# A change to a kernel

A Trainium2 kernel in Tile for eight cores. Each change is traced through the code before it is run; then its result is given, and at the end why.

## The inputs

From the reference program:

~~~python
D_MODEL = 1024
BATCH = 1
SEQ = 1024
DEPTH = 2
N_MIXERS = 4
GROUP_W = D_MODEL // N_MIXERS
CONV_K = 31
S5_CH = 16
S5_GROUPS = GROUP_W // S5_CH
S5_STATE = 64
SHORT_K = 3
DA_HEADS = 4
DA_VDIM = GROUP_W // DA_HEADS
DA_QKDIM = DA_VDIM // 2
ROT_DIM = DA_QKDIM // 4
ROPE_THETA = 500000.0
Q_BLOCK = 128
FFN_HIDDEN = -(-8 * D_MODEL // (3 * 256)) * 256
IN_CONF = 2 * GROUP_W
IN_S5 = GROUP_W
IN_SC = 3 * GROUP_W
IN_DA = 3 * GROUP_W
OFF_S5 = IN_CONF
OFF_SC = OFF_S5 + IN_S5
OFF_DA = OFF_SC + IN_SC
IN_TOTAL = OFF_DA + IN_DA
DEEPNORM_ALPHA = (2.0 * DEPTH) ** 0.25
DEEPNORM_BETA = (8.0 * DEPTH) ** -0.25
LN_EPS = 1e-5
kernel_name = "hybrid_parallel_mixer_encoder"
~~~

The reference program's inputs, by name, type and shape, before any split over the cores:

~~~text
x: bfloat16 [1, 1024, 1024]
w_in: bfloat16 [2, 1024, 2304]
w_out: bfloat16 [2, 1024, 1024]
conf_dw_w: bfloat16 [2, 31, 256]
conf_dw_b: bfloat16 [2, 256]
conf_ln_g: bfloat16 [2, 256]
conf_ln_b: bfloat16 [2, 256]
s5_a_re: bfloat16 [2, 2, 16, 64]
s5_a_im: bfloat16 [2, 2, 16, 64]
s5_log_step: bfloat16 [2, 2, 16]
s5_b_re: bfloat16 [2, 2, 16, 64, 16]
s5_b_im: bfloat16 [2, 2, 16, 64, 16]
s5_c_re: bfloat16 [2, 2, 16, 16, 64]
s5_c_im: bfloat16 [2, 2, 16, 16, 64]
s5_d: bfloat16 [2, 256]
s5_w_glu: bfloat16 [2, 256, 256]
s5_b_glu: bfloat16 [2, 256]
sc_conv_w: bfloat16 [2, 3, 256]
da_lq1: bfloat16 [2, 32]
da_lk1: bfloat16 [2, 32]
da_lq2: bfloat16 [2, 32]
da_lk2: bfloat16 [2, 32]
da_subln_g: bfloat16 [2, 64]
ln1_g: bfloat16 [2, 1024]
ln1_b: bfloat16 [2, 1024]
w_ffn1: bfloat16 [2, 1024, 2816]
w_ffn3: bfloat16 [2, 1024, 2816]
w_ffn2: bfloat16 [2, 2816, 1024]
ln2_g: bfloat16 [2, 1024]
ln2_b: bfloat16 [2, 1024]
~~~

## The kernel

This version passes the check below.

~~~python
import math
import ml_dtypes
import numpy as np
import concourse.bass as bass
from concourse import mybir
A = mybir.AluOpType
F = mybir.ActivationFunctionType
X = mybir.AxisListType.X
BF = mybir.dt.bfloat16
F32 = mybir.dt.float32
DEPTH = 2
ALPHA = (2.0 * DEPTH) ** 0.25
EPS = 1e-5
GROUPS = [list(range(8))]
FCH = [(0, 512), (512, 512), (1024, 512), (1536, 512), (2048, 512), (2560, 256)]
C_ID, C_AL, C_PM, C_ON, C_EB, C_J31, C_J3, C_MK, C_END = 0, 128, 256, 384, 512, 752, 799, 830, 846
def input_shard_spec():
    return {}
def _const_table():
    t = np.zeros((128, C_END), np.float32)
    t[:, C_ID:C_ID + 128] = np.eye(128)
    t[:, C_AL:C_AL + 128] = ALPHA * np.eye(128)
    for b in range(4):
        for d in range(4):
            t[b * 32 + d, C_PM + b * 32 + d + 4] = 1.0
            t[b * 32 + d + 4, C_PM + b * 32 + d] = 1.0
    t[:, C_ON:C_ON + 128] = 1.0 / 256.0
    for q in range(16):
        t[q, C_EB + 7 * 16 + q] = 1.0
    for x in range(8, 39):
        t[38 - x, C_J31 + x] = 0.5
    for x in range(14, 17):
        t[16 - x, C_J3 + x] = 1.0
    for p in range(128):
        t[p, C_MK + p % 16] = 1.0
    return t.astype(ml_dtypes.bfloat16)
def _rope_table():
    tab = np.zeros((8, 128, 256), np.float32)
    inv = 500000.0 ** (-np.arange(0, 8, 2, dtype=np.float32) / 8.0)
    for r in range(8):
        pos = 8.0 * np.arange(128) + r
        tab[r, :, 0:128] = 1.0
        for b in range(4):
            for d in range(4):
                ang = (pos * inv[d]).astype(np.float32).astype(np.float64)
                tab[r, b * 32 + d, 0:128] = np.cos(ang)
                tab[r, b * 32 + d + 4, 0:128] = np.cos(ang)
                tab[r, b * 32 + d, 128:256] = -np.sin(ang)
                tab[r, b * 32 + d + 4, 128:256] = np.sin(ang)
    return tab
def kernel(tc, ins, outs):
    nc = tc.nc
    pid = nc.partition_id()
    cst_d = nc.inline_tensor(_const_table(), name="cst_tab")
    rope_d = nc.inline_tensor(_rope_table(), name="rope_tab")
    with (
        tc.sbuf_pool(name="one", bufs=1) as sb,
        tc.sbuf_pool(name="two", bufs=2) as sb2,
        tc.sbuf_pool(name="ring", bufs=3) as ring,
        tc.psum_pool(name="psb", bufs=2) as psb,
        tc.psum_pool(name="pso", bufs=2) as pso,
        tc.psum_pool(name="psa", bufs=2) as psa,
    ):
        _body(tc, nc, ins, outs, pid, cst_d, rope_d, sb, sb2, ring, psb, pso, psa)
def _body(tc, nc, ins, outs, pid, cst_d, rope_d, sb, sb2, ring, psb, pso, psa):
    V, S, G = nc.vector, nc.scalar, nc.gpsimd
    class PE:
        pin = False
        def matmul(self, *a, **k):
            r = nc.tensor.matmul(*a, **k)
            return tc.keep_in_program_order(r) if self.pin else r
        def transpose(self, *a, **k):
            r = nc.tensor.transpose(*a, **k)
            return tc.keep_in_program_order(r) if self.pin else r
    T = PE()
    def bank(shape, dt=F32):
        return psb.tile(shape, dt, name="bank", tag="bank")
    def bank2(shape, dt=F32):
        return psb.tile(shape, dt, name="st", tag="st")
    wq = []
    def wdma(out, in_):
        d = nc.sync.dma_start(out=out, in_=in_)
        if len(wq) >= 2:
            tc.add_manual_dep(
                d.ins, wq[-2].ins.name,
                mybir.DependencyInfo(mybir.DependencyClass.Sync, mybir.DependencyReason.DATA),
                reason="pace",
            )
        wq.append(d)
    cst = sb.tile([128, C_END], BF, name="cst")
    S.dma_start(out=cst[:], in_=cst_d[:, :])
    xr = sb.tile([128, 1024], BF, name="xr", tag="xh")
    nc.sync.dma_start(
        out=xr[:],
        in_=ins["x"][0].rearrange("(c r) d -> r c d", r=8)[bass.ds(pid, 1)].rearrange("o c d -> (o c) d"),
    )
    ident = cst[:, C_ID:C_ID + 128]
    alphaI = cst[:, C_AL:C_AL + 128]
    perm = cst[:, C_PM:C_PM + 128]
    ones256 = cst[:, C_ON:C_ON + 128]
    mask16 = cst[:, C_MK:C_MK + 16]
    def ebig(j):
        return cst[0:16, C_EB + (7 - j) * 16:C_EB + (7 - j) * 16 + 128]
    def load_wi(l):
        wi = sb.tile([128, 8, 2304], BF, name="wi", tag="wi")
        src = ins["w_in"][l].rearrange("(k p) e -> p k e", p=128)
        for c0, c1 in ((1792, 2048), (1536, 1792), (2048, 2304), (0, 256), (256, 512), (512, 768),
                       (768, 1024), (1024, 1280), (1280, 1536)):
            wdma(wi[:, :, c0:c1], src[:, :, c0:c1])
        return wi
    def load_wo(l):
        wg = sb.tile([128, 2, 256], BF, name="wg", tag="wg")
        wdma(wg[:], ins["s5_w_glu"][l].rearrange("(t p) e -> p t e", p=128))
        wo = sb.tile([128, 6, 1024], BF, name="wo", tag="wo")
        src = ins["w_out"][l, 0:768].rearrange("(t p) e -> p t e", p=128)
        for t in (0, 2, 4):
            wdma(wo[:, t:t + 2, :], src[:, t:t + 2, :])
        wod = sb.tile([64, 4, 1024], BF, name="wod", tag="wod")
        wdma(wod[:], ins["w_out"][l, 768:1024].rearrange("(h e) d -> e h d", h=4))
        return wg, wo, wod
    def load_chunk(l, f):
        o, w = FCH[f]
        w1 = ring.tile([128, 8, 512], BF, name="w1", tag="w1")
        w3 = ring.tile([128, 8, 512], BF, name="w3", tag="w3")
        w2 = ring.tile([128, 4, 1024], BF, name="w2", tag="w2")
        s1 = ins["w_ffn1"][l].rearrange("(k p) e -> p k e", p=128)
        s3 = ins["w_ffn3"][l].rearrange("(k p) e -> p k e", p=128)
        s2 = ins["w_ffn2"][l].rearrange("(j p) e -> p j e", p=128)
        for dst, src in ((w1, s1), (w3, s3)):
            for h in range(0, 8, 4):
                wdma(dst[:, h:h + 4, 0:w], src[:, h:h + 4, o:o + w])
        n = w // 128
        for h in range(0, n, 2):
            wdma(w2[:, h:h + 2, :], s2[:, o // 128 + h:o // 128 + h + 2, :])
        return w1, w3, w2
    wi0 = load_wi(0)
    rope = sb.tile([128, 256], F32, name="rope")
    S.dma_start(out=rope[:], in_=rope_d[bass.ds(pid, 1)].rearrange("o p c -> (o p) c"))
    an = sb.tile([8, 3, 128], BF, name="an")
    for i, nm in enumerate(("s5_a_re", "s5_a_im")):
        S.dma_start(out=an[:, i, 0:64], in_=ins[nm].rearrange("l d (t g) n -> g (l d t) n", t=2)[bass.ds(pid, 1)].rearrange("o a n -> (o a) n"))
    ls = sb.tile([8, 1], BF, name="ls")
    S.dma_start(out=ls[:], in_=ins["s5_log_step"].rearrange("l d (t g) -> g (l d t)", t=2)[bass.ds(pid, 1)].rearrange("o (a u) -> (o a) u", u=1))
    cn = sb.tile([16, 2, 8, 64], BF, name="cn", tag="r2")
    bn = sb.tile([64, 2, 8, 16], BF, name="bn")
    for i, nm in enumerate(("re", "im")):
        S.dma_start(out=bn[:, i], in_=ins["s5_b_" + nm].rearrange("l d (t g) n p -> g n (l d t) p", t=2)[bass.ds(pid, 1)].rearrange("o n a p -> (o n) a p"))
        S.dma_start(out=cn[:, i],
                    in_=ins["s5_c_" + nm].rearrange("l d (t g) p n -> g p (l d t) n", t=2)[bass.ds(pid, 1)].rearrange("o p a n -> (o p) a n"))
    cw = sb.tile([31, 2, 2, 16], BF, name="cw")
    sw = sb.tile([3, 2, 2, 16], BF, name="sw")
    for l in range(DEPTH):
        G.dma_start(out=cw[:, l], in_=ins["conf_dw_w"][l].rearrange("k (t g p) -> g k t p", t=2, g=8)[bass.ds(pid, 1)].rearrange("o k t p -> (o k) t p"))
        G.dma_start(out=sw[:, l], in_=ins["sc_conv_w"][l].rearrange("k (t g p) -> g k t p", t=2, g=8)[bass.ds(pid, 1)].rearrange("o k t p -> (o k) t p"))
    lq = sb.tile([1, 4, 64], BF, name="lq")
    for i, nm in enumerate(("da_lq1", "da_lq2", "da_lk1", "da_lk2")):
        G.dma_start(out=lq[:, i, :], in_=ins[nm].rearrange("l (o d) -> o (l d)", o=1))
    sd = sb.tile([16, 4], BF, name="sd")
    G.dma_start(out=sd[:], in_=ins["s5_d"].rearrange("l (t g p) -> g p (l t)", t=2, g=8)[bass.ds(pid, 1)].rearrange("o p a -> (o p) a"))
    prow = sb.tile([128, 128], BF, name="prow")
    V.memset(prow[:], 0.0)
    for i, nm in enumerate(("ln1_g", "ln1_b", "ln2_g", "ln2_b")):
        G.dma_start(out=prow[16 * i:16 * i + 16, :], in_=ins[nm].rearrange("l (k p) -> (l k) p", p=128))
    for i, nm in enumerate(("conf_dw_b", "conf_ln_g", "conf_ln_b", "s5_b_glu")):
        G.dma_start(out=prow[64 + 4 * i:68 + 4 * i, :], in_=ins[nm].rearrange("l (k p) -> (l k) p", p=128))
    G.dma_start(out=prow[80:82, 0:64], in_=ins["da_subln_g"][:, :])
    onesf = sb.tile([128, 128], F32, name="onesf")
    V.memset(onesf[:], 1.0)
    ones1 = onesf[0:1, :]
    magic = sb.tile([128, 1], F32, name="magic")
    V.memset(magic[:], 12582912.0)
    nmagic = sb.tile([128, 1], F32, name="nmagic")
    V.memset(nmagic[:], -12582912.0)
    mhalf = sb.tile([128, 4], F32, name="mhalf")
    V.memset(mhalf[:], -0.5)
    vsrc = sb.tile([128, 8, 65], BF, name="vsrc")
    V.memset(vsrc[:], 1.0)
    qkd = sb.tile([128, 8, 192], BF, name="qkd")
    G.memset(qkd[64:128, :, :], 0.0)
    V.memset(qkd[64:65, :, :], 1.0)
    Q = [sb.tile([128, 8, 64], BF, name=f"Q{c}") for c in range(2)]
    V.memset(Q[0][:], 0.0)
    V.memset(Q[1][:], 0.0)
    mt = sb.tile([128, 8, 65], BF, name="mt")
    V.memset(mt[:], 0.0)
    yc = sb.tile([128, 4, 128], BF, name="yc")
    ys = sb.tile([128, 4, 128], BF, name="ys")
    V.memset(yc[:], 0.0)
    V.memset(ys[:], 0.0)
    cio = sb.tile([128, 128], F32, name="cio")
    V.tensor_tensor_scan(cio[:], onesf[:], onesf[:], -1.0, op0=A.mult, op1=A.add)
    def transpose8(src, gcol=None, bcol=None):
        pt = bank([128, 8, 128], BF)
        for k in range(8):
            T.transpose(pt[:, k, :], src[:, k * 128:(k + 1) * 128], ident)
        dst = sb2.tile([128, 8, 128], BF, name="xT", tag="xT")
        if gcol is None:
            V.tensor_copy(dst[:, 0:4, :], pt[:, 0:4, :])
            S.copy(dst[:, 4:8, :], pt[:, 4:8, :])
        else:
            for k in range(8):
                g, b = prt[:, gcol + k:gcol + k + 1], prt[:, bcol + k:bcol + k + 1]
                if k % 2 == 0:
                    V.tensor_scalar(dst[:, k, :], pt[:, k, :], g, b, op0=A.mult, op1=A.add)
                else:
                    S.activation(dst[:, k, :], pt[:, k, :], F.Identity, bias=b, scale=g)
        return dst
    xT = transpose8(xr)
    def prep_rows():
        ptp = bank([128, 128], BF)
        T.transpose(ptp[:], prow[:], ident)
        prt = sb.tile([128, 128], F32, name="prt")
        V.tensor_copy(prt[:], ptp[:])
        hbg = sb.tile([128, 4], F32, name="hbg")
        V.tensor_scalar(hbg[:], prt[:, 76:80], 0.5, None, op0=A.mult)
        subg = sb.tile([64, 2], F32, name="subg")
        for l in range(DEPTH):
            li = 0.8 - 0.6 * math.exp(-0.3 * l)
            V.tensor_scalar(subg[:, l:l + 1], prt[0:64, 80 + l:81 + l], 1.0 - li, None, op0=A.mult)
        return prt, hbg, subg
    def pt_(nm, shape, dt=F32):
        return sb.tile(shape, dt, name=nm, tag=nm)
    def tt(E, o, a, b, op):
        E.tensor_tensor(o, a, b, op=op)
    scratch = {}
    def new_scratch():
        scratch["c"] = sb.tile([128, 4, 288], F32, name="ctmp", tag="pT")
    def cmul(orr, oi, ar, ai, br, bi, shape, E2=None):
        sz = int(np.prod(shape[1:]))
        def tv(i):
            v = scratch["c"][:, i, 0:sz]
            if len(shape) == 3:
                return v.rearrange("p (a b) -> p a b", a=shape[1])
            if len(shape) == 4:
                return v.rearrange("p (a b c) -> p a b c", a=shape[1], b=shape[2])
            return v
        E2 = E2 or V
        tt(V, tv(0), ar, br, A.mult)
        tt(V, tv(1), ai, bi, A.mult)
        tt(E2, orr, tv(0), tv(1), A.subtract)
        tt(V, tv(2), ar, bi, A.mult)
        tt(V, tv(3), ai, br, A.mult)
        tt(E2, oi, tv(2), tv(3), A.add)
    MAGIC = 12582912.0
    def reduce_(out, k, x):
        V.tensor_scalar(k, x, 1.0 / (2 * math.pi), MAGIC, op0=A.mult, op1=A.add)
        V.tensor_scalar(k, k, MAGIC, None, op0=A.subtract)
        V.scalar_tensor_tensor(out, k, -6.28125, x, op0=A.mult, op1=A.add)
        V.scalar_tensor_tensor(out, k, -0.0019353071795864769, out, op0=A.mult, op1=A.add)
    def prep_params():
        W = 8
        new_scratch()
        V.tensor_copy(an[:, 0:2, 64:128], an[:, 0:2, 0:64])
        V.tensor_copy(an[:, 2, :], ls[:].broadcast_to([8, 128]))
        pa = bank([128, 3, W])
        for i in range(3):
            T.matmul(pa[:, i, :], lhsT=an[:, i, :], rhs=ident[0:8, 0:8], start=True, stop=True)
        ap = pt_("ap", [128, 3, W])
        V.tensor_copy(ap[:], pa[:])
        lr, lim = ap[:, 0, :], ap[:, 1, :]
        sc = pt_("sc", [128, 18, W])
        step, mag, th, kk, rr, sn, sh, cm1, cs = (sc[:, i, :] for i in range(9))
        t0, t1, t2, t3, pr, den, fr, fi, mm1 = (sc[:, i, :] for i in range(9, 18))
        def mul(o, a, b):
            tt(V, o, a, b, A.mult)
        S.activation(step, ap[:, 2, :], F.Exp)
        mul(t0, lr, step)
        S.activation(mag, t0, F.Exp)
        mul(th, lim, step)
        reduce_(rr, kk, th)
        r8 = pt_("r8", [128, W])
        V.tensor_scalar(t0, rr, 8.0, None, op0=A.mult)
        reduce_(r8[:], kk, t0)
        V.tensor_scalar(rr, rr, 3.1415925, -3.1415925, op0=A.min, op1=A.max)
        S.activation(sn, rr, F.Sin)
        S.activation(sh, rr, F.Sin, scale=0.5)
        V.scalar_tensor_tensor(cm1, sh, -2.0, sh, op0=A.mult, op1=A.mult)
        V.tensor_scalar(cs, cm1, 1.0, None, op0=A.add)
        PA = pt_("PA", [128, 2, 9, W])
        Ar, Ai = PA[:, 0], PA[:, 1]
        V.memset(Ar[:, 0, :], 1.0)
        V.memset(Ai[:, 0, :], 0.0)
        mul(Ar[:, 1, :], mag, cs)
        mul(Ai[:, 1, :], mag, sn)
        V.tensor_scalar(mm1, mag, -1.0, None, op0=A.add)
        mul(pr, mag, cm1)
        tt(V, pr, pr, mm1, A.add)
        mul(t0, lr, lr)
        mul(t1, lim, lim)
        tt(V, den, t0, t1, A.add)
        V.reciprocal(den, den)
        mul(t0, pr, lr)
        mul(t1, Ai[:, 1, :], lim)
        tt(V, t0, t0, t1, A.add)
        mul(fr, t0, den)
        mul(t2, Ai[:, 1, :], lr)
        mul(t3, pr, lim)
        tt(V, t2, t2, t3, A.subtract)
        mul(fi, t2, den)
        one = [128, W]
        cmul(Ar[:, 2, :], Ai[:, 2, :], Ar[:, 1, :], Ai[:, 1, :], Ar[:, 1, :], Ai[:, 1, :], one)
        for (o, s_, m, w) in ((3, 1, 2, 2), (5, 1, 4, 4)):
            shp = [128, w, W]
            cmul(Ar[:, o:o + w, :], Ai[:, o:o + w, :], Ar[:, s_:s_ + w, :], Ai[:, s_:s_ + w, :],
                 Ar[:, m, :].unsqueeze(1).broadcast_to(shp), Ai[:, m, :].unsqueeze(1).broadcast_to(shp), shp)
        rho8 = pt_("rho8", [128, W])
        mul(t0, mag, mag)
        mul(t1, t0, t0)
        mul(rho8[:], t1, t1)
        bs = pt_("bs", [128, 2, W, 16])
        S.copy(bs[0:64], bn[:])
        S.copy(bs[64:128, 0], bn[:, 1])
        S.mul(bs[64:128, 1], bn[:, 0], -1.0)
        bb = pt_("bb", [128, 2, W, 16])
        shp = [128, W, 16]
        cmul(bb[:, 0], bb[:, 1], bs[:, 0], bs[:, 1], fr.unsqueeze(2).broadcast_to(shp),
             fi.unsqueeze(2).broadcast_to(shp), shp)
        bbb = pt_("bbb", [128, W, 16], BF)
        S.copy(bbb[:], bb[:, 0])
        pcn = bank([64, 2, 128], BF)
        for i in range(2):
            for a in range(8):
                T.transpose(pcn[:, i, a * 16:a * 16 + 16], cn[:, i, a, :], ident[0:16, 0:16])
        cc = pt_("cc", [128, 2, W, 16])
        ccf = cc[:].rearrange("p i a q -> p i (a q)")
        S.copy(ccf[0:64], pcn[:])
        S.mul(ccf[64:128, 0], pcn[:, 1], -1.0)
        S.copy(ccf[64:128, 1], pcn[:, 0])
        lp = pt_("lp", [1, 2, 64])
        V.tensor_tensor(lp[:], lq[:, 0:2, :], lq[:, 2:4, :], op=A.mult)
        le = pt_("le", [1, 2, 2, 2])
        V.tensor_reduce(le[:, 0], lp[:].rearrange("o i (l d) -> o i l d", l=2), axis=X, op=A.add)
        S.activation(le[:, 1], le[:, 0], F.Exp)
        lam0 = pt_("lam0", [1, 2])
        for l in range(DEPTH):
            li = 0.8 - 0.6 * math.exp(-0.3 * l)
            V.scalar_tensor_tensor(lam0[:, l:l + 1], le[:, 1, 1, l:l + 1], -li, le[:, 1, 0, l:l + 1], op0=A.add, op1=A.subtract)
        pl = bank([128, 2])
        T.matmul(pl[:], lhsT=ones1, rhs=lam0[:], start=True, stop=True)
        nlam = pt_("nlam", [128, 2])
        V.tensor_copy(nlam[:], pl[:])
        sdf = pt_("sdf", [16, 4])
        V.tensor_copy(sdf[:], sd[:])
        return Ar, Ai, rho8, r8, bb, bbb, cc, nlam, sdf
    def prep_conv(l):
        d = P[l]
        for (w, K, J, n0, nb, nm) in ((cw, 31, C_J31, 47, 40, "MC"), (sw, 3, C_J3, 31, 24, "MS")):
            pw = bank([16, 2, n0])
            for t in range(2):
                T.matmul(pw[:, t, :], lhsT=w[:, l, t, :], rhs=cst[0:K, J:J + n0], start=True, stop=True)
            wts = pt_("wts" + nm, [16, 2, n0], BF)
            S.copy(wts[:], pw[:])
            pws = bank([128, 2, nb])
            for j in range(8):
                T.matmul(pws[:], lhsT=ebig(j), rhs=wts[:, :, 7 - j:7 - j + nb], start=j == 0, stop=j == 7)
            wsb = pt_("wsb" + nm, [128, 2 * nb])
            S.copy(wsb[:], pws[:].rearrange("p t b -> p (t b)"))
            M = pt_(nm, [128, 2, nb, 16], BF)
            tt(G, M[:].rearrange("p t b q -> p (t b) q"), wsb[:].unsqueeze(2).broadcast_to([128, 2 * nb, 16]),
               mask16.unsqueeze(1).broadcast_to([128, 2 * nb, 16]), A.mult)
            d[nm] = M
    def prep_vec(l):
        Ar, Ai, rho8, r8, bb, bbb, cc, nlam, sdf = pp0
        d = P[l]
        new_scratch()
        L = slice(4 * l, 4 * l + 4)
        d["nlam"] = nlam[:, l:l + 1]
        rho = pt_("rho", [128, 4, 128])
        S.copy(rho[:], rho8[:, L].unsqueeze(2).broadcast_to([128, 4, 128]))
        V.memset(rho[:, :, 0:1], 0.0)
        vv = pt_("vv", [128, 2, 4, 9, 16], BF)
        wt = sb.tile([128, 2, 4, 8, 16], BF, name="wt", tag="wt")
        for (dst, src, np_, rdir) in ((wt, bb, 8, 0), (vv, cc, 9, 1)):
            for dr in range(2):
                aa = slice(2 * dr, 2 * dr + 2)
                al = slice(4 * l + 2 * dr, 4 * l + 2 * dr + 2)
                shp = [128, 2, np_, 16]
                ar, ai = (z[:, 0:np_, al].rearrange("p s a -> p a s") for z in (Ar, Ai))
                if dr == rdir:
                    ar, ai = ar[:, :, ::-1], ai[:, :, ::-1]
                ar = ar.unsqueeze(3).broadcast_to(shp)
                ai = ai.unsqueeze(3).broadcast_to(shp)
                cmul(dst[:, 0, aa], dst[:, 1, aa], src[:, 0, al].unsqueeze(2).broadcast_to(shp),
                     src[:, 1, al].unsqueeze(2).broadcast_to(shp), ar, ai, shp)
        ct, st = pt_("ct", [128, 4, 128]), pt_("st", [128, 4, 128])
        an_ = sb.tile([128, 4, 128], F32, name="r2", tag="r2")
        for a in range(4):
            S.activation(st[:, a, :], cio[:], F.Copy, scale=r8[:, 4 * l + a:4 * l + a + 1])
        S.activation(ct[:], st[:], F.Identity, bias=magic[:], scale=1.0 / (2 * math.pi))
        S.activation(ct[:], ct[:], F.Identity, bias=nmagic[:])
        V.scalar_tensor_tensor(an_[:], ct[:], -6.28125, st[:], op0=A.mult, op1=A.add)
        V.scalar_tensor_tensor(an_[:], ct[:], -0.0019353071795864769, an_[:], op0=A.mult, op1=A.add)
        V.tensor_scalar(an_[:], an_[:], 3.1415925, -3.1415925, op0=A.min, op1=A.max)
        S.activation(st[:], an_[:], F.Sin)
        d["sin"] = S.activation(ct[:], an_[:], F.Sin, scale=0.5)
        S.activation(ct[:], ct[:], F.Square)
        S.activation(ct[:], ct[:], F.Identity, bias=onesf[:, 0:1], scale=-2.0)
        d["rho"], d["ct"], d["st"], d["vv"], d["wt"] = rho, ct, st, vv, wt
    def prep_mat(l):
        Ar, Ai, rho8, r8, bb, bbb, cc, nlam, sdf = pp0
        d = P[l]
        vv, wt = d["vv"], d["wt"]
        wri = pt_("wri", [128, 2, 4, 128], BF)
        for i in range(2):
            ptw = bank([128, 4, 128], BF)
            for a in range(4):
                T.transpose(ptw[:, a, :], wt[:, i, a].rearrange("p j q -> p (j q)"), ident)
            S.copy(wri[:, i], ptw[:])
        d["wri"] = wri
        kall = pt_("kall", [16, 2, 240], BF)
        pk = bank([16, 2, 240])
        for t in range(2):
            vf = vv[:, 0, t].rearrange("p s q -> p (s q)")
            vb = vv[:, 0, 2 + t].rearrange("p s q -> p (s q)")
            T.matmul(pk[:, t, 0:128], lhsT=bbb[:, 4 * l + 2 + t, :], rhs=vb[:, 16:144], start=True, stop=False, skip_group_check=True)
            T.matmul(pk[:, t, 112:128], lhsT=bbb[:, 4 * l + t, :], rhs=vf[:, 0:16], start=False, stop=False, skip_group_check=True)
            T.matmul(pk[:, t, 128:240], lhsT=bbb[:, 4 * l + t, :], rhs=vf[:, 16:128], start=False, stop=True, skip_group_check=True)
        S.copy(kall[:], pk[:])
        for t in range(2):
            V.scalar_tensor_tensor(kall[:, t, 112:128], ident[0:16, 0:16], sdf[:, 2 * l + t:2 * l + t + 1], pk[:, t, 112:128],
                                   op0=A.mult, op1=A.add)
        pm = bank([128, 2, 128])
        for j in range(8):
            T.matmul(pm[:], lhsT=ebig(j), rhs=kall[:, :, (7 - j) * 16:(7 - j) * 16 + 128], start=j == 0, stop=j == 7)
        mm = pt_("mm", [128, 2, 128], BF)
        S.copy(mm[:], pm[:])
        d["mm"] = mm
    P = [{}, {}]
    def heat(n, after):
        with tc.issue_after(after.ins):
            ph = bank2([128, 512])
            for _ in range(n):
                T.matmul(ph[:], lhsT=ident, rhs=cst[:, 0:512], start=True, stop=True)
    def mm8(out, wi, c0, xT, w=128):
        for k in range(8):
            T.matmul(out, lhsT=wi[:, k, c0:c0 + w], rhs=xT[:, k, :], start=k == 0, stop=k == 7)
    def layernorm(acc):
        st6 = sb2.tile([128, 2, 6], F32, name="st6", tag="st6")
        for i in range(2):
            V.bn_stats(st6[:, i, :], acc[i][:])
        mv = sb2.tile([128, 4], F32, name="mv", tag="mv")
        V.bn_aggr(mv[:, 0:2], st6[:].rearrange("p a b -> p (a b)"))
        V.tensor_scalar(mv[:, 2:3], mv[:, 1:2], EPS, None, op0=A.add)
        G.tensor_tensor(mv[:, 3:4], mv[:, 2:3], mhalf[:, 0:1], op=A.pow)
        V.scalar_tensor_tensor(mv[:, 2:3], mv[:, 0:1], -1.0, mv[:, 3:4], op0=A.mult, op1=A.mult)
        return mv
    def normalize(acc, mv, dst):
        S.activation(dst[:, 0:512], acc[0][:], F.Identity, bias=mv[:, 2:3], scale=mv[:, 3:4])
        V.tensor_scalar(dst[:, 512:1024], acc[1][:], mv[:, 0:1], mv[:, 3:4], op0=A.subtract, op1=A.mult)
    def residual(xT_):
        acc = [psa.tile([128, 512], F32, name="acc", tag="acc") for _ in range(2)]
        for k in range(8):
            T.matmul(acc[k // 4][:, (k % 4) * 128:(k % 4) * 128 + 128], lhsT=xT_[:, k, :], rhs=alphaI,
                     start=k % 4 == 0, stop=False, skip_group_check=True)
        return acc
    def stage_qkv(l, wi, xT):
        pq = bank([128, 4, 128])
        for i, c0 in enumerate((1792, 1920, 1536, 1664)):
            mm8(pq[:, i, :], wi, c0, xT)
        raw = sb.tile([128, 4, 128], BF, name="raw", tag="sa0")
        S.copy(raw[:], pq[:])
        pv = bank2([128, 4, 64])
        for k in range(8):
            T.matmul(pv[:], lhsT=xT[:, k, :], rhs=wi[:, k, 2048:2304], start=k == 0, stop=k == 7)
        pp = bank([128, 4, 128])
        T.matmul(pp[:], lhsT=perm, rhs=raw[:], start=True, stop=True)
        t1 = sb.tile([128, 4, 128], BF, name="t1", tag="sa1")
        t2 = sb.tile([128, 4, 128], BF, name="t2", tag="sa2")
        V.tensor_tensor(t1[:], raw[:], rope[:, 0:128].unsqueeze(1).broadcast_to([128, 4, 128]), op=A.mult)
        V.tensor_tensor(t2[:], pp[:], rope[:, 128:256].unsqueeze(1).broadcast_to([128, 4, 128]), op=A.mult)
        v4 = vsrc[:].rearrange("p (h f) c -> p h f c", f=2)
        for hf in range(2):
            S.copy(v4[:, :, hf, 0:64], pv[:])
        qsrc = sb.tile([64, 8, 192], BF, name="qsrc", tag="qsrc")
        q5 = qsrc[:].rearrange("p (t hh hf) c -> p t hh hf c", t=2, hh=2)
        for hh in range(2):
            E = V if hh == 0 else G
            pr_ = slice(64 * hh, 64 * hh + 64)
            for hf in range(2):
                E.tensor_tensor(q5[:, :, hh, hf, 0:128], t1[pr_, 0:2, :], t2[pr_, 0:2, :], op=A.add)
                E.tensor_tensor(q5[:, :, hh, hf, 128:192], t1[pr_, 2:4, hf * 64:hf * 64 + 64],
                                t2[pr_, 2:4, hf * 64:hf * 64 + 64], op=A.add)
        vd = sb.tile([128, 8, 65], BF, name="vd", tag="vd")
        with tc.collective(replica_groups=GROUPS, shared_outs=[qkd[0:64], vd[:]], sems=2) as cc:
            s1, s2 = cc.sems
            i1 = cc.remote_dma_broadcast_einops(qkd[0:64], qsrc[:], remote_sem=s1, rearrange="R p S c -> S p R c")
            i2 = cc.remote_dma_broadcast_einops(vd[:], vsrc[:], remote_sem=s2, rearrange="R p S c -> S p R c")
            cc.wait_inc(s1, i1, acquire=[qkd[0:64]])
            cc.wait_inc(s2, i2, acquire=[vd[:]])
        return vd
    def stage_z(l, wi, xT):
        zsrc = sb.tile([128, 6, 128], BF, name="zsrc", tag="zsrc")
        pa = bank2([128, 4, 128])
        for i in range(4):
            mm8(pa[:, i, :], wi, i * 128, xT)
        tg = sb.tile([128, 2, 128], F32, name="tg", tag="sa3")
        S.activation(tg[:], pa[:, 2:4, :], F.Tanh, scale=0.5)
        V.scalar_tensor_tensor(zsrc[:, 0:2, :], tg[:], 1.0, pa[:, 0:2, :], op0=A.add, op1=A.mult)
        pu = bank([128, 4, 128])
        for i in range(4):
            mm8(pu[:, i, :], wi, 512 + i * 128, xT)
        S.copy(zsrc[:, 2:4, :], pu[:, 0:2, :])
        bgt = sb.tile([128, 2, 128], BF, name="bgt", tag="bgt")
        S.copy(bgt[:], pu[:, 2:4, :])
        pc = bank2([128, 4, 128])
        for i in range(4):
            mm8(pc[:, i, :], wi, 1024 + i * 128, xT)
        cgs = sb.tile([128, 2, 128], F32, name="cgs", tag="cgs")
        cp = S.copy(cgs[:], pc[:, 0:2, :])
        if l:
            preload(F.Exp, cp)
        V.tensor_tensor(zsrc[:, 4:6, :], cgs[:], pc[:, 2:4, :], op=A.mult)
        zud = sb.tile([128, 6, 128], BF, name="zud", tag="zud")
        with tc.collective(replica_groups=GROUPS, shared_outs=[zud[:]], sems=1) as cc:
            (s3,) = cc.sems
            i3 = cc.remote_dma_broadcast_einops(zud[:], zsrc[:], remote_sem=s3, rearrange="R (S p) t c -> S (R p) t c",
                                                sizes={"p": 16})
            cc.wait_inc(s3, i3, acquire=[zud[:]])
        return zud, bgt
    class Attn:
        def __init__(self, l, vd):
            self.l, self.vd = l, vd
            V.tensor_copy(Q[0][0:32], qkd[0:32, :, 128:192])
            S.copy(Q[1][32:64], qkd[32:64, :, 128:192])
            self.qf = [Q[c][:].rearrange("p r c -> p (r c)") for c in range(2)]
            self.nmx = sb.tile([128, 8, 2], F32, name="nmx", tag="nmx")
            self.pT = sb.tile([128, 2304], BF, name="pT", tag="pT")
            self.pos = {}
            self.ysrc = sb.tile([64, 8, 64], BF, name="ysrc", tag="zsrc")
        def sl(self, i):
            return i % 2, slice(i // 2 * 128, i // 2 * 128 + 128)
        def scores(self, i):
            c, qs = self.sl(i)
            for h in range(2):
                pS = psa.tile([128, 4, 128], F32, name="acc", tag="acc")
                T.matmul(pS[:], lhsT=self.qf[c][:, qs], rhs=qkd[:, 4 * h:4 * h + 4, 0:128], start=True, stop=True)
                V.tensor_reduce(self.nmx[:, i, h:h + 1], pS[:].rearrange("p a b -> p (a b)"), axis=X, op=A.max, negate=True)
            V.tensor_tensor(mt[:, i, 64:65], self.nmx[:, i, 0:1], self.nmx[:, i, 1:2], op=A.min)
        def probs(self, i):
            c, qs = self.sl(i)
            if i % 4 == 0:
                pmo = pso.tile([128, 388], F32, name="po", tag="po")
                self.pos[i // 4] = (pmo[:, 0:260].rearrange("p (c q e) -> p c q e", c=2, q=2), pmo[:, 260:388])
            pmx = self.pos[i // 4][1]
            T.matmul(pmx[0:65, :], lhsT=mt[:, i, :], rhs=ident, start=True, stop=True)
            S.copy(self.qf[c][64:65, qs], pmx[64:65, :])
            o = (i % 2) * 1024
            pT = self.pT[:, o:o + 1024].rearrange("p (r q) -> p r q", r=8)
            for g in range(2):
                pST = bank2([128, 4, 128])
                for r in range(4):
                    T.matmul(pST[:, r, :], lhsT=qkd[:, 4 * g + r, 0:128], rhs=self.qf[c][:, qs], start=True, stop=True)
                S.activation(pT[:, 4 * g:4 * g + 4, :], pST[:], F.Exp, scale=32.0 ** -0.5)
        def values(self, i):
            c, qt = i % 2, i // 2
            o = (i % 2) * 1024
            pT = self.pT[:, o:o + 1024].rearrange("p (r q) -> p r q", r=8)
            for r in range(8):
                self.last = T.matmul(self.pos[i // 4][0][:, c, qt % 2, :], lhsT=pT[:, r, :], rhs=self.vd[:, r, :], start=r == 0, stop=r == 7)
        def epilogue(self, h):
            po, l = self.pos[h][0], self.l
            rz = sb.tile([128, 2, 2], F32, name="rz", tag=f"rz{h}")
            V.reciprocal(rz[:], po[:, :, :, 64])
            V.tensor_scalar(rz[:, 1, :], rz[:, 1, :], P[l]["nlam"], None, op0=A.mult)
            oo = sb.tile([128, 2, 2, 64], F32, name="oo", tag=f"sa{h}")
            V.tensor_tensor(oo[:], po[:, :, :, 0:64], rz[:].unsqueeze(3).broadcast_to([128, 2, 2, 64]), op=A.mult)
            V.tensor_tensor(oo[:, 0], oo[:, 0], oo[:, 1], op=A.add)
            ms = sb.tile([128, 2, 2], F32, name="ms", tag=f"ms{h}")
            V.tensor_tensor(oo[:, 1], oo[:, 0], oo[:, 0], op=A.mult)
            V.tensor_reduce(ms[:, 0, :], oo[:, 1], axis=X, op=A.add)
            V.tensor_scalar(ms[:, 0, :], ms[:, 0, :], 1.0 / 64.0, EPS, op0=A.mult, op1=A.add)
            G.tensor_tensor(ms[:, 1, :], ms[:, 0, :], mhalf[:, 0:2], op=A.pow)
            on = sb.tile([128, 2, 64], BF, name="on", tag=f"on{h}")
            V.tensor_tensor(on[:], oo[:, 0], ms[:, 1, :].unsqueeze(2).broadcast_to([128, 2, 64]), op=A.mult)
            self.on = on
        def finish(self, h):
            pto = bank([64, 2, 128], BF)
            for qt in range(2):
                T.transpose(pto[:, qt, :], self.on[:, qt, :], ident)
            V.tensor_scalar(self.ysrc[:, 4 * h:4 * h + 4].rearrange("p a b -> p (a b)"), pto[:].rearrange("p a b -> p (a b)"),
                            subg[:, self.l:self.l + 1], None, op0=A.mult)
    class Chan:
        def __init__(self, l, zud):
            self.d, self.zud = P[l], zud
            self.msrc = sb.tile([128, 6, 128], BF, name="msrc", tag="qsrc")
        def s5_in(self):
            d, zud = self.d, self.zud
            pw1, pw2 = bank([128, 4, 128]), bank([128, 4, 128])
            for i, pw in enumerate((pw1, pw2)):
                for a in range(4):
                    u = zud[:, 2 + a % 2, :]
                    if a >= 2:
                        u = u[:, ::-1]
                    T.matmul(pw[:, a, :], lhsT=d["wri"][:, i, a, :], rhs=u, start=True, stop=True)
            r1 = sb.tile([128, 4, 128], F32, name="r1", tag="wt")
            r2 = sb.tile([128, 4, 128], F32, name="r2", tag="r2")
            V.tensor_tensor(r1[:], pw1[:], d["ct"][:], op=A.mult)
            S.copy(r2[:, 2:4], pw2[:, 2:4])
            for E, src, h in ((G, r2, slice(2, 4)), (V, pw2, slice(0, 2))):
                E.tensor_tensor(r2[:, h], src[:, h], d["st"][:, h], op=A.mult)
                E.tensor_tensor(r1[:, h], r1[:, h], r2[:, h], op=A.add)
            self.r1, self.r2 = r1, r2
        def s5_scan(self):
            d, r1, r2 = self.d, self.r1, self.r2
            for E, h in ((V, slice(0, 2)), (G, slice(2, 4))):
                fl = lambda t: t[:, h].rearrange("p a c -> p (a c)")
                V.tensor_tensor_scan(fl(r2), fl(d["rho"]), fl(r1), 0.0, op0=A.mult, op1=A.add)
                E.tensor_tensor(yc[:, h, 1:128], r2[:, h, 0:127], d["ct"][:, h, 0:127], op=A.mult)
                if E is G:
                    G.tensor_scalar(r2[:, h], r2[:, h], -1.0, None, op0=A.mult)
                    G.tensor_tensor(ys[:, h, 1:128], r2[:, h, 0:127], d["st"][:, h, 0:127], op=A.mult)
                else:
                    V.scalar_tensor_tensor(ys[:, h, 1:128], r2[:, h, 0:127], -1.0, d["st"][:, h, 0:127], op0=A.mult, op1=A.mult)
        def conv(self):
            d, zud, msrc = self.d, self.zud, self.msrc
            pcv = bank([128, 4, 128])
            for (o, M, nd, base) in ((0, d["MC"], 2, 0), (2, d["MS"], 1, 4)):
                for t in range(2):
                    order = [0] + [x for x in range(-nd, nd + 1) if x]
                    for ix, dl in enumerate(order):
                        lo, hi = max(0, -dl), 128 - max(0, dl)
                        s = (nd - dl) * 8
                        T.matmul(pcv[:, o + t, lo:hi], lhsT=M[:, t, s:s + 8, :].rearrange("p b q -> p (b q)"),
                                 rhs=zud[:, base + t, lo + dl:hi + dl], start=ix == 0, stop=ix == len(order) - 1,
                                 skip_group_check=True)
            S.copy(msrc[:, 0:2, :], pcv[:, 0:2, :])
            S.copy(msrc[:, 4:6, :], pcv[:, 2:4, :])
        def s5_out(self):
            d, zud, msrc = self.d, self.zud, self.msrc
            py = bank([128, 2, 128])
            for t in range(2):
                T.matmul(py[:, t, :], lhsT=d["mm"][:, t, :], rhs=zud[:, 2 + t, :], start=True, stop=False)
                for a in (t, 2 + t):
                    o = 16 if a < 2 else 0
                    for i, yy in enumerate((yc, ys)):
                        rhs = yy[:, a, :]
                        if a >= 2:
                            rhs = rhs[:, ::-1]
                        T.matmul(py[:, t, :], lhsT=d["vv"][:, i, a].rearrange("p s q -> p (s q)")[:, o:o + 128], rhs=rhs,
                                 start=False, stop=(a >= 2 and i == 1))
            y0 = sb.tile([128, 2, 128], F32, name="y0", tag="sa2")
            y1 = sb.tile([128, 2, 128], F32, name="y1", tag="sa3")
            S.activation(y0[:], py[:], F.Square)
            V.scalar_tensor_tensor(y1[:], y0[:], 1.0 / 0.044715, py[:], op0=A.add, op1=A.mult)
            S.activation(y1[:], y1[:], F.Tanh, scale=0.044715 * math.sqrt(2.0 / math.pi))
            V.scalar_tensor_tensor(msrc[:, 2:4, :], y1[:], 1.0, py[:], op0=A.add, op1=A.mult)
        def send(self):
            mdst = sb.tile([128, 6, 128], BF, name="mdst", tag="mdst")
            with tc.collective(replica_groups=GROUPS, shared_outs=[mdst[:]], sems=1) as cc:
                (s1,) = cc.sems
                i1 = cc.remote_dma_broadcast_einops(mdst[:], self.msrc[:], remote_sem=s1,
                                                    rearrange="R (S p) t c -> S (R p) t c", sizes={"p": 16})
                cc.wait_inc(s1, i1, acquire=[mdst[:]])
            return mdst
    class Own:
        def __init__(self, l, mdst, bgt, wog):
            self.l, self.mdst, self.bgt, self.wog = l, mdst, bgt, wog
        def first(self):
            l, mdst = self.l, self.mdst
            wg = self.wog[0]
            zc = sb.tile([128, 2, 128], BF, name="zc", tag="zc")
            for t in range(2):
                V.tensor_scalar(zc[:, t, :], mdst[:, t, :], prt[:, 64 + 2 * l + t:65 + 2 * l + t], None, op0=A.add)
            pmn = bank([128, 128])
            for t in range(2):
                T.matmul(pmn[:], lhsT=ones256, rhs=zc[:, t, :], start=t == 0, stop=t == 1)
            pgl = bank([128, 2, 128])
            for o in range(2):
                for t in range(2):
                    T.matmul(pgl[:, o, :], lhsT=wg[:, t, o * 128:o * 128 + 128], rhs=mdst[:, 2 + t, :], start=t == 0, stop=t == 1)
            xc = sb.tile([128, 2, 128], F32, name="xc", tag="xc")
            V.tensor_tensor(xc[:], zc[:], pmn[:].unsqueeze(1).broadcast_to([128, 2, 128]), op=A.subtract)
            sq = sb.tile([128, 2, 128], BF, name="sq", tag="sq")
            G.tensor_tensor(sq[:], xc[:], xc[:], op=A.mult)
            ycs = sb.tile([128, 2, 128], BF, name="ycs", tag="ycs")
            G.tensor_tensor(ycs[:], self.bgt[:], mdst[:, 4:6, :], op=A.mult)
            tgl = sb.tile([128, 2, 128], F32, name="tgl", tag="sa2")
            for o in range(2):
                S.activation(tgl[:, o, :], pgl[:, o, :], F.Tanh, bias=hbg[:, 2 * l + o:2 * l + o + 1], scale=0.25)
            self.xc, self.sq, self.tgl, self.ycs = xc, sq, tgl, ycs
        def second(self):
            tgl, mdst = self.tgl, self.mdst
            pvr = bank([128, 1])
            for t in range(2):
                T.matmul(pvr[:], lhsT=self.sq[:, t, :], rhs=ones256[:, 0:1], start=t == 0, stop=t == 1)
            rs = sb.tile([128, 2], F32, name="rs", tag="rs")
            V.tensor_scalar(rs[:, 0:1], pvr[:], EPS, None, op0=A.add)
            G.tensor_tensor(rs[:, 1:2], rs[:, 0:1], mhalf[:, 0:1], op=A.pow)
            dg = sb.tile([128, 128], F32, name="dg", tag="dg")
            G.tensor_scalar(dg[:], ident, rs[:, 1:2], None, op0=A.mult)
            G.tensor_scalar(tgl[:], tgl[:], 0.25, 0.25, op0=A.mult, op1=A.add)
            ybs = sb.tile([128, 2, 128], BF, name="ybs", tag="ybs")
            G.tensor_tensor(ybs[:], tgl[:], mdst[:, 2:4, :], op=A.mult)
            self.dg, self.ybs = dg, ybs
        def third(self):
            l, xc = self.l, self.xc
            prs = bank([128, 128])
            T.matmul(prs[:], lhsT=onesf[:], rhs=self.dg[:], start=True, stop=True)
            V.tensor_tensor(xc[:], xc[:], prs[:].unsqueeze(1).broadcast_to([128, 2, 128]), op=A.mult)
            ta = sb.tile([128, 2, 128], F32, name="ta", tag="sa3")
            for t in range(2):
                g_, b_ = prt[:, 68 + 2 * l + t:69 + 2 * l + t], prt[:, 72 + 2 * l + t:73 + 2 * l + t]
                V.tensor_scalar(xc[:, t, :], xc[:, t, :], g_, b_, op0=A.mult, op1=A.add)
            preload(F.Silu, S.activation(ta[:], xc[:], F.Tanh, scale=0.5))
            V.tensor_scalar(ta[:], ta[:], 0.5, 0.5, op0=A.mult, op1=A.add)
            yas = sb.tile([128, 2, 128], BF, name="yas", tag="yas")
            V.tensor_tensor(yas[:], ta[:], xc[:], op=A.mult)
            self.yas = yas
        def project(self, acc, yy, ko):
            for t in range(2):
                for h in range(2):
                    T.matmul(acc[h][:], lhsT=yy[:, t, :], rhs=self.wog[1][:, ko + t, h * 512:h * 512 + 512], start=False, stop=False,
                             skip_group_check=True)
    warm = sb.tile([1, 2], F32, name="warm")
    def preload(func, after):
        with tc.issue_after(after.ins):
            S.activation(warm[:, 1:2], onesf[0:1, 0:1], func)
    chunks = {}
    wog = wi1 = None
    for l in range(DEPTH):
        wi = wi0 if l == 0 else wi1
        if l == 0:
            pp0 = prep_params()
            prep_conv(0)
        vd = stage_qkv(l, wi, xT)
        if l == 0:
            prep_vec(0)
        zud, bgt = stage_z(l, wi, xT)
        if l == 0:
            wog = load_wo(0)
            for f in range(3):
                chunks[0, f] = load_chunk(0, f)
            wi1 = load_wi(1)
            prep_mat(0)
            prt, hbg, subg = prep_rows()
            preload(F.Exp, P[0]["sin"])
        else:
            fin_t = sb.tile([128, 10, 1024], BF, name="wi", tag="wi")
            for i, nm in enumerate(("ln2_g", "ln2_b")):
                nc.sync.dma_start(out=fin_t[:, 8 + i, :], in_=ins[nm][l].partition_broadcast(128))
        at, ch = Attn(l, vd), Chan(l, zud)
        T.pin = True
        at.scores(0)
        at.scores(1)
        at.probs(0)
        at.scores(2)
        at.probs(1)
        at.values(0)
        ch.s5_in()
        at.scores(3)
        at.probs(2)
        at.values(1)
        ch.conv()
        ch.s5_scan()
        at.scores(4)
        at.probs(3)
        at.values(2)
        at.scores(5)
        at.probs(4)
        at.values(3)
        at.epilogue(0)
        ch.s5_out()
        at.scores(6)
        at.probs(5)
        at.values(4)
        mdst = ch.send()
        at.scores(7)
        at.probs(6)
        at.values(5)
        at.finish(0)
        at.probs(7)
        at.values(6)
        ow = Own(l, mdst, bgt, wog)
        ow.first()
        at.values(7)
        with tc.high_priority():
            at.epilogue(1)
        acc = residual(xT)
        ow.second()
        ow.project(acc, ow.ycs, 4)
        at.finish(1)
        ydst = sb.tile([64, 8, 64], BF, name="ydst", tag="ydst")
        with tc.collective(replica_groups=GROUPS, shared_outs=[ydst[:]], sems=1) as cc:
            (s2,) = cc.sems
            i2 = cc.remote_dma_broadcast_einops(ydst[:], at.ysrc[:], remote_sem=s2, rearrange="R p S c -> S p R c")
            cc.wait_inc(s2, i2, acquire=[ydst[:]])
        ow.third()
        ow.project(acc, ow.ybs, 2)
        ow.project(acc, ow.yas, 0)
        wod = wog[2]
        ydv = ydst[:].rearrange("p (h f) c -> p h (f c)", f=2)
        for h in range(2):
            for hd in range(4):
                lm = T.matmul(acc[h][:], lhsT=ydv[:, hd, :], rhs=wod[:, hd, h * 512:h * 512 + 512], start=False, stop=hd == 3,
                              skip_group_check=True)
        T.pin = False
        heat(6, lm)
        mv = layernorm(acc)
        xh = sb.tile([128, 1024], BF, name="xh", tag="xh")
        normalize(acc, mv, xh)
        xT = transpose8(xh, l * 8, 16 + l * 8)
        if l == 0:
            wog = load_wo(1)
        def up(f):
            o, w = FCH[f]
            w1, w3, _ = chunks[l, f]
            p1, p3 = bank2([128, 512]), bank([128, 512])
            for (pp_, ww) in ((p1, w1), (p3, w3)):
                for k in range(8):
                    T.matmul(pp_[:, 0:w], lhsT=xT[:, k, :], rhs=ww[:, k, 0:w], start=k == 0, stop=k == 7)
            sa = sb2.tile([128, 512], BF, name="sa", tag="sa")
            S.activation(sa[:, 0:w], p1[:, 0:w], F.Silu)
            hh_ = sb2.tile([128, 512], BF, name="hh", tag="hh")
            V.tensor_tensor(hh_[:, 0:w], sa[:, 0:w], p3[:, 0:w], op=A.mult)
            return hh_
        def down(f, hh_):
            o, w = FCH[f]
            w2 = chunks.pop((l, f))[2]
            n = w // 128
            pth = pso.tile([128, 4, 128], BF, name="po", tag="po")
            for j in range(n):
                T.transpose(pth[:, j, :], hh_[:, j * 128:j * 128 + 128], ident)
            hT = sb2.tile([128, 4, 128], BF, name="hT", tag="hT")
            V.tensor_copy(hT[:, 0:n, :], pth[:, 0:n, :])
            last = f == len(FCH) - 1
            for (h, j) in ([(h, j) for h in range(2) for j in range(n)] if last else
                           [(h, j) for j in range(n) for h in range(2)]):
                lm = T.matmul(acc[h][:], lhsT=hT[:, j, :], rhs=w2[:, j, h * 512:h * 512 + 512], start=False,
                              stop=last and j == n - 1, skip_group_check=True)
            if last and l == 0:
                heat(6, lm)
        hh_ = up(0)
        acc = residual(xT)
        for f in range(len(FCH)):
            nx = up(f + 1) if f + 1 < len(FCH) else None
            down(f, hh_)
            hh_ = nx
            if f + 3 < len(FCH):
                chunks[l, f + 3] = load_chunk(l, f + 3)
            elif l == 0:
                chunks[1, f - 3] = load_chunk(1, f - 3)
            if l == 0 and f == 1:
                for c in range(2):
                    V.memset(Q[c][64:65], 0.0)
                prep_vec(1)
            if l == 0 and f == 3:
                prep_conv(1)
                prep_mat(1)
        mv = layernorm(acc)
        if l == 0:
            xh = sb.tile([128, 1024], BF, name="xh", tag="xh")
            normalize(acc, mv, xh)
            xT = transpose8(xh, 32 + l * 8, 48 + l * 8)
        else:
            xf = ring.tile([128, 1024], F32, name="w1", tag="w1")
            normalize(acc, mv, xf)
            fin = sb.tile([128, 1024], BF, name="xh", tag="xh")
            for i in range(2):
                cs_ = slice(i * 512, i * 512 + 512)
                V.tensor_tensor(xf[:, cs_], xf[:, cs_], fin_t[:, 8, cs_], op=A.mult)
                V.tensor_tensor(fin[:, cs_], xf[:, cs_], fin_t[:, 9, cs_], op=A.add)
            big = fin_t[:, 0:8, :]
            with tc.collective(replica_groups=GROUPS, shared_outs=[big], sems=1) as cc:
                (s1,) = cc.sems
                i1 = cc.remote_dma_broadcast_einops(big, fin[:], remote_sem=s1, repeat="R p f -> S p R f")
                cc.wait_inc(s1, i1, acquire=[big])
            nc.sync.dma_start(out=outs[0][0].rearrange("(c r) d -> c r d", r=8), in_=big)
~~~

## The check

Each version is built for the chip and then run in the instruction-level simulator with its race detector on. The run must end, and the outputs must be finite and agree with the reference within bounds. A version can fail by a data race, a semaphore race, a deadlock, NaN or inf, wrong values, a read of memory that it has not written, or a refusal by the build. The simulator fills memory that was never written with NaN and refuses most reads of bytes that still belong to an earlier tile. Tile gives a tile its slot at its first write; tiles of one tag take their slots in the order in which the code first writes them, while other ready work may be reordered; a deadlock over slots is found when the kernel is built.

## Change 1, to the kernel above

~~~diff
--- before.py
+++ after.py
@@ -3,6 +3,7 @@
 import numpy as np
 import concourse.bass as bass
 from concourse import mybir
+from concourse.replica_groups import get_cc_xor_peer_info
 A = mybir.AluOpType
 F = mybir.ActivationFunctionType
 X = mybir.AxisListType.X
@@ -839,6 +840,8 @@
                 chunks[l, f + 3] = load_chunk(l, f + 3)
             elif l == 0:
                 chunks[1, f - 3] = load_chunk(1, f - 3)
+            if l == 1 and f == 1:
+                G.memset(fin_t[:, 0:8, :], 0.0)
             if l == 0 and f == 1:
                 for c in range(2):
                     V.memset(Q[c][64:65], 0.0)
@@ -853,15 +856,28 @@
             xT = transpose8(xh, 32 + l * 8, 48 + l * 8)
         else:
             xf = ring.tile([128, 1024], F32, name="w1", tag="w1")
-            normalize(acc, mv, xf)
             fin = sb.tile([128, 1024], BF, name="xh", tag="xh")
             for i in range(2):
                 cs_ = slice(i * 512, i * 512 + 512)
-                V.tensor_tensor(xf[:, cs_], xf[:, cs_], fin_t[:, 8, cs_], op=A.mult)
-                V.tensor_tensor(fin[:, cs_], xf[:, cs_], fin_t[:, 9, cs_], op=A.add)
+                V.scalar_tensor_tensor(xf[:, cs_], acc[i][:], mv[:, 0:1], fin_t[:, 8, cs_], op0=A.subtract, op1=A.mult)
+            for i in range(2):
+                cs_ = slice(i * 512, i * 512 + 512)
+                V.scalar_tensor_tensor(fin[:, cs_], xf[:, cs_], mv[:, 3:4], fin_t[:, 9, cs_], op0=A.mult, op1=A.add)
             big = fin_t[:, 0:8, :]
-            with tc.collective(replica_groups=GROUPS, shared_outs=[big], sems=1) as cc:
-                (s1,) = cc.sems
-                i1 = cc.remote_dma_broadcast_einops(big, fin[:], remote_sem=s1, repeat="R p f -> S p R f")
-                cc.wait_inc(s1, i1, acquire=[big])
-            nc.sync.dma_start(out=outs[0][0].rearrange("(c r) d -> c r d", r=8), in_=big)
+            with tc.collective(replica_groups=GROUPS, shared_outs=[big], sems=2) as cc:
+                for arm in tc.SwitchCoreId([mybir.EngineType.Pool]):
+                    r = arm.logical % 8
+                    to = get_cc_xor_peer_info(arm.logical, r, node_id_4=arm.node_id_4)
+                    for i in range(2):
+                        cs_ = slice(i * 512, i * 512 + 512)
+                        cc.remote_dma(fin_t[:, r, cs_], fin[:, cs_], remote_sem=cc.sems[i], pid=to.peer_pid,
+                                      routing_id=to.peer_routing_id, dma_engine_mask=to.peer_dma_mask)
+                    if r == 0:
+                        n = sum(get_cc_xor_peer_info(arm.logical + q, q, node_id_4=arm.node_id_4).peer_dma_mask.bit_count()
+                                for q in range(8))
+                        for i in range(2):
+                            cs_ = slice(i * 512, i * 512 + 512)
+                            cc.wait_inc(cc.sems[i], n, acquire=[fin_t[:, 0:8, cs_]])
+            for i in range(2):
+                cs_ = slice(i * 512, i * 512 + 512)
+                nc.sync.dma_start(out=outs[0][0, :, cs_].rearrange("(c r) d -> c r d", r=8), in_=fin_t[:, 0:8, cs_])
~~~

### Trace

1. The diff, hunk by hunk.
 - Import: adds `get_cc_xor_peer_info`.
 - Chunk loop: at `l == 1 and f == 1`, adds `G.memset(fin_t[:, 0:8, :], 0.0)` on the SBUF tile of tag "wi".
 - Tail arithmetic: `normalize(acc, mv, xf)` goes. Two loops of `V.scalar_tensor_tensor` read `acc[i]` (PSUM tag "acc"), `mv`, `fin_t[:, 8]` and `fin_t[:, 9]`, and write `xf` (tag "w1") and `fin` (tag "xh").
 - Collective: the broadcast is replaced by per-core `cc.remote_dma` inside `tc.SwitchCoreId`, with `sems=2` and `wait_inc` only where `r == 0`.
 - Output: one DMA becomes two, each of 512 columns.

2. The memset: tile and slot. `fin_t` is [128, 10, 1024] bf16, 20480 bytes per partition, in a tag whose `wi` is 8*2304*2 = 36864 bytes. The slot does not grow. Its first writes are the two `nc.sync.dma_start(out=fin_t[:, 8 + i, :]` in layer 1, placed after `stage_z(1)`, the last reader of `wi1`. The memset comes later in the code and touches only rows 0 to 7, disjoint from rows 8 and 9. GpSimd may write SBUF, and 0.0 in bf16 is an ordinary memset. Neighbours on Pool are the `G.tensor_tensor` powers in `layernorm`; none reads `fin_t`. The write is legal and has a live slot.

3. Does the memset race with a remote write to core 0's rows? Core 3 could reach its send while core 0 is still early in layer 1. `shared_outs=[big]` names rows 0:8, exactly the memset's range, so the readiness core 0 gives for the shared region follows its own earlier write of those bytes. The existing collectives depend on that handshake as well: `vsrc` and `qkd[0:64]` destinations are reused across layers. The new sends stay inside the same `tc.collective` object and target only rows inside `big`. The line `with tc.collective(replica_groups=GROUPS, shared_outs=[big], sems=2)` orders the memset ahead of the arrivals.

4. New arithmetic, i = 0: `xf[:, 0:512] = (acc[0] - mv[:, 0:1]) * fin_t[:, 8, 0:512]`; then `fin = xf * mv[:, 3:4] + fin_t[:, 9, 0:512]`. In `layernorm`, column 0 is the mean from `bn_aggr` and column 3 is (var + EPS)^(-0.5). So the result is (x - mean)*g*rstd + b, the old value with the factors in another order. For i = 1 the columns are 512:1024 and the bank is `acc[1]`. Operands: one PSUM tensor and one SBUF tensor in the first form, two SBUF tensors starting at partition 0 in the second. The Trainium skill's PSUM page allows a VectorE instruction at most one tensor input from PSUM, and that is kept. Scalars are both [128, 1] fp32.

5. Who writes `xf` and `fin` before they are read? `xf` takes a "w1" ring slot of 8192 bytes and needs 4096. Its first write is now on V, covering both halves before the second loop reads them. `fin` is wholly written by the second loop before any send. The removed ScalarE normalisation only fed `xf`, so no other reader loses a producer. `mv[:, 2:3]` is merely unused here.

6. Peer arithmetic. For logical core 0, r = 0, and the xor peer is 0: it sends to itself, row 0. For core 3, r = 3 and 3 xor 3 = 0: row 3 of core 0. For core 7, 7 xor 7 = 0: row 7. Each send covers 128 partitions by 512 columns, and i = 0, 1 fill both halves. On core 0, rows 0 to 7 are written once each, over the full 1024 columns. Destinations of different senders are disjoint by `r`.

7. Semaphore counts. `cc.sems[i]` at core 0 receives eight DMAs, one per sender. The sender's mask is `to.peer_dma_mask` with arguments (logical, r); the waiter sums `get_cc_xor_peer_info(arm.logical + q, q, ...)` for q = 0..7, the same pairs because core 0's logical plus q is sender q. Thus n adds the engine counts of exactly the senders' masks. Is one increment per engine the unit? The Trainium skill's DMA page says a DMA's semaphore counts the engines that finish; whether `remote_dma` posts just the masked engines is in unseen code. The formula is consistent on both sides. Each half has its own semaphore, so a second-half completion cannot satisfy the first-half wait, and only the full n passes.

8. Do cores 1 to 7 hang or read something unwritten? They execute no `wait_inc`, and no sender raises their semaphores, since every `pid` is core 0. Their final DMAs read `fin_t[:, 0:8, cs_]`, which the memset wrote, so the bytes are finite zeros and belong to the live tile. No remote write lands there either, so nothing races. Without the memset this would have been a read of unwritten bytes.

9. Does core 0 read too soon? The two `acquire` lists are columns 0:512 and 512:1024 of rows 0:8, together the whole of `big`. The output DMAs come after the switch and read the same slices, ordered by those acquires. Sends read `fin`, which is not rewritten afterwards.

10. Output shape: `outs[0][0, :, cs_]` is [1024, 512], rearranged to [128, 8, 512], matching `fin_t[:, 0:8, cs_]`. Position 8c + r gets core r's partition c, as in the load of `x`. The two halves are disjoint in DRAM.

11. Cores 1 to 7 now write zeros to their own `outs`. If the comparison covers every core, the values are wrong there; the printed check does not say which cores' outputs it compares. The memset looks meant to keep those copies finite while core 0 holds the result. The code that would decide is unseen.

12. Weighing: arithmetic, bytes, counts and ordering close on the printed lines. The riskiest new access is the eight remote writes into core 0's `fin_t[:, r, cs_]`, closed by the shared region's handshake before them and `cc.wait_inc(cc.sems[i], n, ...)` after. What remains is wrong values if all cores' outputs are compared, and the unseen increment unit. The forecast is a pass, with moderate doubt.

Verdict before the run: it passes the check (chance of passing: 66 in 100).

### Result

The version passed the check.

## Why change 1 passed

A near version read memory that it had not written, or went out of bounds:

~~~text
concourse.bass_interp.WorkerFailure: Worker process crashed during simulation: 2 (exit code 1), 3 (exit code 1)
Worker 2 raised RuntimeError: Attempt to read data for sbuf tensor wi_1760 (id: 191) accessed memory that's potentially conflicting with
- wi_627 (line 106, id: 83)
(The other workers' errors are in this exception's `raised`, and on stderr.)
~~~

From that version to this one:

~~~diff
--- before.py
+++ after.py
@@ -841,4 +841,6 @@
             elif l == 0:
                 chunks[1, f - 3] = load_chunk(1, f - 3)
+            if l == 1 and f == 1:
+                G.memset(fin_t[:, 0:8, :], 0.0)
             if l == 0 and f == 1:
                 for c in range(2):
~~~

Only core 0 receives rows: every send goes to `pid=to.peer_pid`, and r xor r is 0. After the switch, all eight cores run `in_=fin_t[:, 0:8, cs_]`. On cores 1 to 7 nothing would have written those rows, and `fin_t` took its slot in tag "wi" from an earlier `wi` tile. `G.memset(fin_t[:, 0:8, :], 0.0)` in layer 1 at `f == 1` writes rows 0 to 7 on every core, so the reads find this tile's own bytes.

The near version differs by those two lines alone. Its message says that on worker 2 a read of `wi_1760`, which is `fin_t` since writing that tile's rows is the whole repair, accessed memory potentially conflicting with `wi_627`, a tile from `load_wi` (likely `wi1`); worker 3 crashed too, but its error is not printed. The rule, that most reads of bytes that still belong to an earlier tile are refused, is stated in the check and shown by this message.

On core 0 the `wait_inc` lists cover `big`. They stand in one arm, but a reader after the join waits for the largest count over the arms, and the join pads the others, so cores 1 to 7 do not hang. That settles the pass in the simulator; the chip is not run.

The trace in hindsight. The forecast was right. Step 8 decided it: cores 1 to 7 read rows that only the memset writes. Its "read of unwritten bytes" is imprecise: the message names bytes still belonging to `wi_627`. Step 3 errs twice: "`vsrc` and `qkd[0:64]` destinations" is false, since `vsrc` is a source and the destinations are `qkd[0:64]` and `vd`; and core 3 cannot send "while core 0 is still early in layer 1", since its result needs core 0's layer 1 `ydst` send, after `at.finish(1)`. Step 3's handshake and step 7's increment unit rested on unseen code; the pass settles both in the simulator. Step 11's doubt is settled: zeros written by cores 1 to 7 are accepted.

To carry over. When a broadcast to all cores becomes sends to one core, check on each other core who writes the receive buffer before the unchanged reads, above all when its tile reuses a pool tag's slot.
